# A change to a kernel

A Trainium2 kernel in Tile for eight cores. Each change is traced through the code before it is run; then its result is given, and at the end why.

## The inputs

From the reference program:

~~~python
D_MODEL = 1024
BATCH = 1
SEQ = 2048
DEPTH = 1
CHUNK = 64
ROPE_THETA = 10000.0
EPS = 1e-6
NEG_INF = -1e30
ATT_HEAD_DIM = 64
ATT_WIDTH = D_MODEL // 2
ATT_HEADS = ATT_WIDTH // ATT_HEAD_DIM
ATT_KV_HEADS = ATT_HEADS // 4
ATT_GROUP = ATT_HEADS // ATT_KV_HEADS
KV_WIDTH = ATT_KV_HEADS * ATT_HEAD_DIM
WINDOW = 128
WINDOW_CHUNKS = WINDOW // CHUNK
WIN_KEYS = WINDOW_CHUNKS * CHUNK
HGRN_WIDTH = D_MODEL - ATT_WIDTH
HGRN_EXPAND = 128
HGRN_HEADS = HGRN_WIDTH // HGRN_EXPAND
HGRN_HEAD_K = HGRN_EXPAND
HGRN_HEAD_V = HGRN_WIDTH // HGRN_HEADS
D_MIX = ATT_WIDTH + HGRN_WIDTH
_IN_SIZES = (ATT_WIDTH, KV_WIDTH, KV_WIDTH, ATT_WIDTH,
             HGRN_WIDTH, HGRN_WIDTH, HGRN_WIDTH, HGRN_WIDTH)
P_IN = int(sum(_IN_SIZES))
SPLIT_POINTS = tuple(int(v) for v in np.cumsum(_IN_SIZES)[:-1])
kernel_name = "hybrid_swa_sink_hgrn2_block"
_drawn_inputs = setup_float32
def setup_float32(seed: int = 0) -> dict:
    key = jax.random.key(0)
    ks = jax.random.split(key, 8)
    x = jax.random.normal(ks[0], (BATCH, SEQ, D_MODEL), jnp.float32)
    w_norm_pre = 1.0 + 0.01 * jax.random.normal(ks[1], (DEPTH, D_MODEL), jnp.float32)
    w_in = jax.random.normal(ks[2], (DEPTH, D_MODEL, P_IN), jnp.float32) * D_MODEL ** -0.5
    attn_sinks = 0.5 * jax.random.normal(ks[3], (DEPTH, ATT_HEADS), jnp.float32)
    hgrn_lb = 0.1 * jax.random.normal(ks[4], (DEPTH + 1, HGRN_WIDTH), jnp.float32)
    hgrn_norm = 1.0 + 0.01 * jax.random.normal(ks[5], (DEPTH, HGRN_HEAD_V), jnp.float32)
    w_out = jax.random.normal(ks[6], (DEPTH, D_MIX, D_MODEL), jnp.float32) * D_MIX ** -0.5
    w_norm_post = 1.0 + 0.01 * jax.random.normal(ks[7], (DEPTH, D_MODEL), jnp.float32)
    return {"x": x, "w_norm_pre": w_norm_pre, "w_in": w_in, "attn_sinks": attn_sinks,
            "hgrn_lb": hgrn_lb, "hgrn_norm": hgrn_norm, "w_out": w_out,
            "w_norm_post": w_norm_post}
def setup_float32(seed=0):
    import zlib
    import numpy as np
    out = dict(_drawn_inputs(seed))
    spreads = {}
    factors = {'w_norm_pre': 3.397, 'attn_sinks': 64.0, 'hgrn_norm': 37.797, 'w_norm_post': 46.243}
    for name, (base, spread) in spreads.items():
        noise = np.random.default_rng([zlib.crc32(name.encode()), seed]).standard_normal(out[name].shape)
        drawn = base * np.exp(spread * noise) if base else spread * noise
        out[name] = __import__('jax').numpy.asarray(drawn.astype(out[name].dtype))
    for name, factor in factors.items():
        out[name] = (out[name] * factor).astype(out[name].dtype)
    return out
def setup_inputs():
    return {k: jnp.asarray(v).astype(jnp.bfloat16) for k, v in setup_float32(0).items()}
~~~

## The kernel

This version passes the check below.

~~~python
import ml_dtypes
import numpy as np
import concourse.bass as bass
from concourse import mybir
from concourse.replica_groups import get_cc_xor_peer_info
BF = mybir.dt.bfloat16
F32 = mybir.dt.float32
ACT = mybir.ActivationFunctionType
OP = mybir.AluOpType
AX = mybir.AxisListType
GROUPS = [list(range(8))]
EPS = 1e-6
QA, KA, VA, ZA, QR, FR, IR, ZR = 0, 512, 640, 768, 1280, 1792, 2304, 2816
def input_shard_spec():
    return {}
def _tables():
    bf = ml_dtypes.bfloat16
    ident = np.eye(128, dtype=np.float32)
    rot = np.zeros((128, 128), np.float32)
    for b in (0, 64):
        for d in range(32):
            rot[b + d + 32, b + d] = -1.0
            rot[b + d, b + d + 32] = 1.0
    mats = np.concatenate([ident, rot], axis=1).astype(bf)
    inv = 10000.0 ** (-np.arange(32, dtype=np.float64) / 32)
    pos = np.arange(-64, 2048, dtype=np.float64)
    ang = np.tile(inv, 4)[:, None] * pos[None, :]
    cs = np.stack([np.cos(ang), np.sin(ang)], axis=1).astype(np.float32).astype(bf)
    m = (np.arange(128)[None, :] >= np.arange(128)[:, None]).astype(np.float32)
    rk = np.zeros((8, 4), np.float32)
    rk[0] = -1e30
    return mats, cs, m, rk
def kernel(tc, ins, outs):
    nc = tc.nc
    out = outs[0]
    mats_np, cs_np, m_np, rk_np = _tables()
    mats_d = nc.inline_tensor(mats_np, name="cmats")
    cs_d = nc.inline_tensor(cs_np, name="ccs")
    m_d = nc.inline_tensor(m_np, name="cmask")
    rk_d = nc.inline_tensor(rk_np, name="crank")
    with (
        tc.sbuf_pool(name="sb", bufs=1) as sb,
        tc.sbuf_pool(name="wk", bufs=2) as wk,
        tc.psum_pool(name="pj", bufs=4) as pj,
        tc.psum_pool(name="tp", bufs=2) as tp,
        tc.psum_pool(name="ms", bufs=2) as ms,
    ):
        mats = sb.tile([128, 2, 128], BF, name="mats")
        nc.scalar.dma_start(out=mats[:], in_=mats_d[:].rearrange("p (a b) -> p a b", a=2))
        ident, rotm = (mats[:, i, :] for i in range(2))
        vecs = sb.tile([128, 24], BF, name="vecs")
        pid = nc.sync.partition_id()
        x = ins["x"][0]
        xin = sb.tile([128, 2, 1024], BF, name="xin")
        xh_t = sb.tile([64, 1024], BF, name="xh_t")
        xh = xh_t[:, :]
        dg = sb.tile([128, 3, 128], BF, name="dg")
        for t in range(2):
            nc.sync.dma_start(out=xin[:, t, :], in_=x[bass.ds(pid * 256 + t * 128, 128), :])
        with nc.allow_non_contiguous_dma(reason="small vectors"):
            nc.sync.dma_start(out=vecs[:, 0:8], in_=ins["w_norm_pre"][0].rearrange("(k p) -> p k", p=128))
        wi = ins["w_in"][0].rearrange("(k p) c -> p k c", p=128)
        wo = ins["w_out"][0]
        def load_w(c0, n, name):
            t = sb.tile([128, 8, n], BF, name=name)
            nc.sync.dma_start(out=t[:], in_=wi[:, :, c0 : c0 + n])
            return t
        wf = sb.tile([128, 8, 512], BF, name="wf")
        for half in range(2):
            nc.sync.dma_start(out=wf[:, :, 256 * half : 256 * half + 256], in_=wi[:, :, FR + 256 * half : FR + 256 * half + 256])
            if half == 0:
                nc.sync.dma_start(out=xh[0:64, :], in_=x[bass.ds((pid * 256 + 1984) % 2048, 64), :])
        with nc.allow_non_contiguous_dma(reason="small vectors"):
            for a in range(2):
                nc.sync.dma_start(out=vecs[:, 8 + 4 * a : 12 + 4 * a], in_=ins["hgrn_lb"][a].rearrange("(h p) -> p h", p=128))
        wi_ = load_w(IR, 512, "wi_")
        cs = sb.tile([128, 2, 320], BF, name="cs")
        nc.sync.dma_start(out=cs[:], in_=cs_d[:, :, bass.ds(pid * 256, 320)])
        rk = sb.tile([128, 4], F32, name="rk")
        nc.sync.dma_start(out=rk[:], in_=rk_d[bass.ds(pid, 1), :].flatten().partition_broadcast(128))
        wkv = load_w(KA, 256, "wkv")
        m_sb = sb.tile([128, 128], F32, name="m_sb")
        nc.sync.dma_start(out=m_sb[:], in_=m_d[:])
        sink_b = sb.tile([128, 8], BF, name="sink_b")
        nc.sync.dma_start(out=sink_b[:], in_=ins["attn_sinks"][0].partition_broadcast(128))
        with nc.allow_non_contiguous_dma(reason="small vectors"):
            nc.sync.dma_start(out=vecs[:, 16:17], in_=ins["hgrn_norm"].rearrange("a p -> p a"))
        wq = load_w(QA, 512, "wq")
        wqr = load_w(QR, 512, "wqr")
        wzr = load_w(ZR, 512, "wzr")
        xc = sb.tile([128, 2, 512], BF, name="xc")
        wpc = sb.tile([128, 512], BF, name="wpc")
        wza = sb.tile([128, 8, 512], BF, name="wza")
        wout = sb.tile([128, 8, 1024], BF, name="wout")
        wpost = sb.tile([128, 1024], BF, name="wpost")
        warm = sb.tile([128, 512], BF, name="warm")
        nc.vector.memset(warm[:], 1.0)
        neghalf = sb.tile([128, 4], F32, name="neghalf")
        nc.gpsimd.memset(neghalf[:], -0.5)
        ss = sb.tile([128, 3, 2], F32, name="ss")
        nc.gpsimd.memset(ss[:], 1.0)
        scmask = sb.tile([128, 512], BF, name="scmask")
        nc.gpsimd.memset(scmask[:], 1.0)
        nc.gpsimd.memset(scmask[:].rearrange("p (c l) -> p c l", l=64)[:, :, 0:1], 0.0)
        kblk = sb.tile([128, 2, 2, 320], BF, name="kblk")
        nc.gpsimd.memset(kblk[:], 0.0)
        at = sb.tile([128, 2, 4, 128], BF, name="at")
        nc.gpsimd.memset(at[:], 0.0)
        mask_i = sb.tile([128, 4, 128], mybir.dt.int32, name="mask_i")
        vf = sb.tile([128, 24], F32, name="vf")
        hT = sb.tile([128, 8, 320], BF, name="hT")
        rs = sb.tile([128, 3], F32, name="rs")
        mq = sb.tile([128, 3], F32, name="mq")
        wpre = vf[:, 0:8].unsqueeze(2)
        lbd = sb.tile([128, 4], F32, name="lbd")
        lb = sb.tile([128, 4], F32, name="lb")
        olb = sb.tile([128, 4], F32, name="olb")
        sg = sb.tile([128, 2, 4, 128], F32, name="sg")
        lf = sb.tile([128, 2, 4, 128], F32, name="lf")
        kk = sb.tile([128, 2, 4, 128], BF, name="kk")
        ek = sb.tile([128, 2, 4, 128], BF, name="ek")
        kd = sb.tile([128, 2, 4, 128], BF, name="kd")
        eq = sg
        dec = sb.tile([128, 2, 4, 2], F32, name="dec")
        glast = sb.tile([128, 2, 4, 2], F32, name="glast")
        i_sb = sb.tile([128, 2, 512], BF, name="i_sb")
        kb = sb.tile([128, 320], BF, name="kb")
        k1 = sb.tile([128, 320], BF, name="k1")
        k2 = sb.tile([128, 320], BF, name="k2")
        v_sb = sb.tile([128, 4, 128], BF, name="v_sb")
        kdt = sb.tile([128, 2, 4, 128], BF, name="kdt")
        s1 = sb.tile([128, 4, 128], F32, name="s1")
        s2 = sb.tile([128, 4, 128], F32, name="s2")
        c1 = sb.tile([128, 4], F32, name="c1")
        d01 = sb.tile([128, 4], F32, name="d01")
        dtot = sb.tile([128, 4], F32, name="dtot")
        msg = sb.tile([128, 8, 66], BF, name="msg")
        ev1 = sb.tile([128, 8, 66], BF, name="ev1")
        msg2 = sb.tile([128, 8, 64], BF, name="msg2")
        ev2 = sb.tile([128, 8, 64], BF, name="ev2")
        pm = sb.tile([128, 7], F32, name="pm")
        nc.gpsimd.memset(msg2[:, 0, :], 0.0)
        st = sb.tile([128, 7, 64], F32, name="st")
        sinkf = sb.tile([128, 8], F32, name="sinkf")
        nsink = sb.tile([128, 8], F32, name="nsink")
        qd = sb.tile([128, 2, 4, 128], BF, name="qd")
        qT = sb.tile([128, 2, 4, 128], BF, name="qT")
        mx = sb.tile([128, 2, 8], F32, name="mx")
        negm = sb.tile([128, 2, 8], F32, name="negm")
        rsum = sb.tile([128, 2, 8], F32, name="rsum")
        P = sb.tile([128, 2, 8, 128], BF, name="P")
        PT = sb.tile([128, 2, 8, 128], BF, name="PT")
        sza = sb.tile([128, 2, 4, 128], BF, name="sza")
        gzr = sb.tile([128, 2, 512], BF, name="gzr")
        cat = sb.tile([128, 8, 256], BF, name="cat")
        hsv = sb.tile([128, 1], F32, name="hsv")
        T = sb.tile([128, 2, 4, 128], BF, name="T")
        osb = sb.tile([128, 1024], BF, name="osb")
        got = sb.tile([128, 7, 1024], BF, name="got")
        osc = sb.tile([64, 2, 1024], BF, name="osc")
        goc = sb.tile([128, 7, 1024], BF, name="goc")
        cosb, sinb = cs[:, 0, :], cs[:, 1, :]
        o = out[0].rearrange("(r t p) c -> r t p c", t=2, p=128)
        def tok(t):
            return slice(64 + 128 * t, 192 + 128 * t)
        def proj_f(w, t, mid=None, at_=2):
            ps = pj.tile([128, 4, 128], F32, name="ps")
            for m in range(4):
                if m == at_ and mid:
                    mid()
                for k in range(8):
                    nc.tensor.matmul(ps[:, m, :], w[:, k, m * 128 : m * 128 + 128], hT[:, k, tok(t)], start=(k == 0), stop=(k == 7))
            return ps
        def proj_t(w, t, mid=None):
            ps = pj.tile([128, 512], F32, name="ps")
            for k in range(8):
                if k == 4 and mid:
                    mid()
                nc.tensor.matmul(ps[:], hT[:, k, tok(t)], w[:, k, :], start=(k == 0), stop=(k == 7))
            return ps
        def bc(v, n=128):
            return v.unsqueeze(2).to_broadcast([128, 4, n])
        def flat(v):
            return v.rearrange("p a b -> p (a b)")
        def quad(v):
            return v.rearrange("p (a b) -> p a b", a=4)
        def gate(t):
            for h in range(4):
                nc.vector.tensor_scalar(sg[:, t, h, :], sg[:, t, h, :], olb[:, h : h + 1], lb[:, h : h + 1], OP.mult, OP.add)
            nc.vector.tensor_scalar(kk[:, t], sg[:, t], -1.0, 1.0, OP.mult, OP.add)
        def cumlog(t):
            lff = flat(lf[:, t])
            nc.vector.tensor_tensor_scan(lff, scmask[:], lff, 0.0, OP.mult, OP.add)
            Gv = lf[:, t].rearrange("p h (c l) -> p h c l", l=64)
            nc.vector.tensor_copy(glast[:, t].unsqueeze(3), Gv[:, :, :, 63:64])
            nc.vector.tensor_tensor(Gv[:, :, 0, :], Gv[:, :, 0, :], bc(glast[:, t, :, 0], 64), OP.subtract)
        def kd_transposes(t):
            pt = tp.tile([128, 4, 128], BF, name="pt")
            for h in range(4):
                nc.tensor.transpose(pt[:, h, :], kd[:, t, h, :], ident)
            return pt
        def local_state(t):
            u = ms.tile([128, 4, 128], F32, name="mps")
            for h in range(4):
                nc.tensor.matmul(u[:, h, :], kdt[:, t, h, :], i_sb[:, t, h * 128 : h * 128 + 128], start=True, stop=True)
            return u
        def rope_a(t, ps):
            qb = wk.tile([128, 4, 128], BF, name="qb")
            nc.scalar.copy(qb[:], ps[:])
            t1 = wk.tile([128, 4, 128], BF, name="t1")
            t2 = wk.tile([128, 4, 128], BF, name="t2")
            nc.vector.tensor_tensor(t1[:], qb[:], cosb[:, tok(t)].unsqueeze(1).to_broadcast([128, 4, 128]), OP.mult)
            nc.vector.tensor_tensor(t2[:], qb[:], sinb[:, tok(t)].unsqueeze(1).to_broadcast([128, 4, 128]), OP.mult)
            return t1, t2
        def rope_b(t, t1, t2):
            pr_ = ms.tile([128, 4, 128], F32, name="mps")
            if t == 0:
                nc.tensor.matmul(flat(pr_[:]), ident, flat(t1[:]), start=True, stop=False)
            nc.tensor.matmul(flat(pr_[:]), rotm, flat(t2[:]), start=(t == 1), stop=True)
            if t == 0:
                nc.scalar.copy(qT[:, t], pr_[:])
            else:
                nc.vector.tensor_tensor(qT[:, t], pr_[:], t1[:], OP.add)
        def scores(t, jj):
            sc = pj.tile([128, 4, 128], F32, name="ps")
            for j2 in range(2):
                j = 2 * jj + j2
                for c in range(2):
                    k0 = 128 * t + 64 * c
                    keys = kblk[:, j // 2, :, k0 : k0 + 128]
                    dst = sc[64 * c : 64 * c + 64, 2 * j2 : 2 * j2 + 2, :]
                    if c == 0:
                        keys = keys.rearrange("p i (b l) -> p i b l", b=2)[:, :, ::-1, :]
                        dst = dst.rearrange("p i (b l) -> p i b l", b=2)
                    nc.tensor.matmul(dst, qT[:, t, j, 64 * c : 64 * c + 64], keys, start=True, stop=True)
            return sc
        def halo_mask(sc):
            nc.scalar.activation(sc[0:64, :, 64:128], sc[0:64, :, 64:128], ACT.Identity, bias=rk[0:64, 0:1])
        def row_max(t, jj, sc):
            us = slice(4 * jj, 4 * jj + 4)
            nc.vector.tensor_reduce(mx[:, t, us], sc[:], AX.X, OP.max)
            nc.vector.scalar_tensor_tensor(negm[:, t, us], mx[:, t, us], -0.125, nsink[:, us], OP.mult, OP.min)
        def exps(t, jj, sc):
            for q in range(4):
                u = 4 * jj + q
                nc.scalar.activation(P[:, t, u, :], sc[:, q, :], ACT.Exp, scale=0.125, bias=negm[:, t, u : u + 1], accum_out=rsum[:, t, u : u + 1])
        def denominators(t):
            es = wk.tile([128, 8], F32, name="es")
            nc.vector.tensor_tensor(es[:], sinkf[:], negm[:, t], OP.add)
            nc.scalar.activation(es[:], es[:], ACT.Exp)
            return es
        def normalise(t, es, eng):
            nc.vector.tensor_tensor(es[:], es[:], rsum[:, t], OP.add)
            nc.vector.reciprocal(es[:], es[:])
            for us in (slice(0, 4), slice(4, 8)):
                eng.tensor_tensor(P[:, t, us, :], P[:, t, us, :], bc(es[:, us]), OP.mult)
        def p_transposes(t):
            pt = tp.tile([128, 8, 128], BF, name="pt")
            for q in range(8):
                nc.tensor.transpose(pt[:, q, :], P[:, t, q, :], ident)
            return pt
        def p_copy(t, pt):
            (nc.vector.tensor_copy if t == 0 else nc.scalar.copy)(PT[:, t], pt[:])
        def pv(t):
            PTv = PT[:, t].rearrange("p (j i) l -> p i j l", j=4)
            po = ms.tile([128, 4, 128], F32, name="mps")
            for c in range(2):
                for s in range(2):
                    for i in range(2):
                        nc.tensor.matmul(
                            po[64 * i : 64 * i + 64, 2 * s : 2 * s + 2, 64 * c : 64 * c + 64],
                            v_sb[:, 2 * t + c, 64 * s : 64 * s + 64],
                            PTv[:, i, 2 * s : 2 * s + 2, 64 * c : 64 * c + 64],
                            start=True,
                            stop=True,
                        )
            return po
        def pv_cat(t, po, ls):
            ts_ = slice(128 * t + ls.start, 128 * t + ls.stop)
            nc.vector.scalar_tensor_tensor(cat[:, 0:4, ts_], po[:, :, ls], 0.5, sza[:, t, :, ls], OP.mult, OP.mult)
        def z_tanh(ps):
            th = wk.tile([128, 512], F32, name="yw")
            nc.scalar.activation(th[:], ps, ACT.Tanh, scale=0.5)
            return th
        def z_mul(dst, th, ps):
            nc.vector.scalar_tensor_tensor(dst, th[:], 1.0, ps, OP.add, OP.mult)
        def intra(t):
            pa = ms.tile([128, 4, 128], F32, name="mps")
            for h in range(4):
                nc.tensor.matmul(pa[:, h, :], kd[:, t, h, :], qd[:, t, h, :], start=True, stop=True)
            nc.vector.copy_predicated(at[:, t], mask_i[:], pa[:])
        def hgrn_mm(t):
            po = pj.tile([128, 4, 128], F32, name="ps")
            for h in range(4):
                nc.tensor.matmul(po[:, h, :], at[:, t, h, :], i_sb[:, t, h * 128 : h * 128 + 128], start=True, stop=False)
                nc.tensor.matmul(po[:, h, :], qd[:, t, h, :], T[:, t, h, :], start=False, stop=True)
            return po
        def hgrn_stat(t, po):
            o2 = wk.tile([128, 4], F32, name="o2")
            for h in range(4):
                junk = wk.tile([128, 512], BF, name="junk")
                nc.scalar.activation(junk[:, 0:128], po[:, h, :], ACT.Square, accum_out=o2[:, h : h + 1])
            r4 = wk.tile([128, 4], F32, name="r4")
            ms4 = wk.tile([128, 4], F32, name="ms4")
            nc.gpsimd.tensor_scalar(ms4[:], o2[:], 1.0 / 128, EPS, OP.mult, OP.add)
            nc.gpsimd.tensor_tensor(r4[:], ms4[:], neghalf[:], OP.pow)
            return r4
        def hgrn_norm(t, po, r4):
            hr = wk.tile([128, 4, 128], BF, name="hr")
            for h in range(4):
                nc.vector.scalar_tensor_tensor(hr[:, h, :], po[:, h, :], r4[:, h : h + 1], gzr[:, t, h * 128 : h * 128 + 128], OP.mult, OP.mult)
            return hr
        def hgrn_cat(t, hr):
            pt = tp.tile([128, 4, 128], BF, name="pt")
            for h in range(4):
                nc.tensor.transpose(pt[:, h, :], hr[:, h, :], ident)
            for h in (0, 2):
                nc.scalar.activation(cat[:, 4 + h : 6 + h, 128 * t : 128 * t + 128], pt[:, h : h + 2], ACT.Copy, scale=hsv[:])
        pieces = ((0, 512), (512, 256), (768, 256))
        def out_mm(t, n, py, ks):
            c0, w = pieces[n]
            for k in ks:
                nc.tensor.matmul(py[:, 0:w], cat[:, k, 128 * t : 128 * t + 128], wout[:, k, c0 : c0 + w], start=(k == 0), stop=(k == 7))
        def out_sq(n, py, y2):
            junk = wk.tile([128, 512], BF, name="junk")
            w = pieces[n][1]
            nc.scalar.activation(junk[:, 0:w], py[:, 0:w], ACT.Square, scale=1.0 / 32, accum_out=y2[:, n : n + 1])
        def out_w(n, py, yw):
            c0, w = pieces[n]
            nc.vector.tensor_tensor(yw[:, c0 : c0 + w], py[:, 0:w], wpost[:, c0 : c0 + w], OP.mult)
        def post(yr, yw):
            yn = wk.tile([128, 512], BF, name="yn")
            nc.scalar.activation(yn[:], yw[:, 512:1024], ACT.Copy, scale=yr[:])
            nc.vector.scalar_tensor_tensor(osb[:, 0:512], yw[:, 0:512], yr[:], xin[:, 0, 0:512], OP.mult, OP.add)
            nc.vector.tensor_tensor(osb[:, 512:1024], yn[:], xin[:, 0, 512:1024], OP.add)
        def half_mm(c, n, py, ks, order):
            for k in ks:
                for h in range(2):
                    c0 = 512 * h + 256 * n
                    nc.tensor.matmul(
                        py[64 * h : 64 * h + 64, 0:256],
                        cat[:, k, 128 + 64 * c : 192 + 64 * c],
                        wout[:, k, c0 : c0 + 256],
                        start=(k == order[0]),
                        stop=(k == order[7]),
                    )
        def half_sq(n, py, y2):
            junk = wk.tile([128, 512], BF, name="junk")
            nc.scalar.activation(junk[:, 0:256], py[:, 0:256], ACT.Square, scale=1.0 / 32, accum_out=y2[:, n : n + 1])
        def half_w(n, py, yw):
            cs_ = slice(256 * n, 256 * n + 256)
            nc.vector.tensor_tensor(yw[:, cs_], py[:, 0:256], wpc[:, cs_], OP.mult)
        def half_first(y2):
            u = wk.tile([128, 1], F32, name="yu")
            nc.vector.tensor_copy(u[64:128, :], y2[0:64, 0:1])
            nc.vector.tensor_scalar(u[64:128, :], u[64:128, :], y2[64:128, 0:1], EPS, OP.add, OP.add)
            return u
        def half_rstd(u, y2):
            v = wk.tile([64, 1], F32, name="yv")
            nc.vector.tensor_scalar(v[:], y2[64:128, 1:2], u[64:128, :], None, OP.add)
            ln = wk.tile([64, 1], F32, name="ln1")
            nc.scalar.activation(ln[:], y2[0:64, 1:2], ACT.Ln, bias=v[:])
            yr = wk.tile([128, 1], F32, name="yr2")
            nc.scalar.activation(yr[0:64, :], ln[:], ACT.Exp, scale=-0.5)
            nc.scalar.activation(yr[64:128, :], ln[:], ACT.Exp, scale=-0.5)
            return yr
        def half_out(c, yr, yw):
            yn = wk.tile([128, 512], BF, name="yn")
            nc.vector.tensor_scalar(yn[:], yw, yr[:], None, OP.mult)
            for h in range(2):
                hp = slice(64 * h, 64 * h + 64)
                nc.vector.tensor_tensor(osc[:, c, 512 * h : 512 * h + 512], yn[hp, :], xc[hp, c, :], OP.add)
        def gather():
            def rows(i, ranks):
                if i == 0:
                    return o[ranks, 0].rearrange("r p c -> p r c")
                return o[ranks, 1][:, 64 * i - 64 : 64 * i, :].rearrange("r p c -> p r c")
            parts = [(osb[:], got[:])] + [(osc[:, c, :], goc[64 * c : 64 * c + 64]) for c in range(2)]
            with tc.collective(replica_groups=GROUPS, shared_outs=[got[:], goc[:]], sems=21, stream="gather") as cc:
                for arm in tc.SwitchCoreId([mybir.EngineType.Pool, mybir.EngineType.SP], n=128):
                    rank = arm.logical % 8
                    if rank == 0:
                        cc.wait_entry_barrier(synchronizes=[])
                        for i, (mine, theirs) in enumerate(parts):
                            nc.sync.dma_start(out=rows(i, slice(0, 1)), in_=mine.unsqueeze(1))
                            for ranks in (((1,), (2,), (4,), (5,), (6,), (3, 7)), ((1, 2), (4, 5, 6), (3, 7)), ((1, 2), (4, 5, 6), (3, 7)))[i]:
                                step = ranks[1] - ranks[0] if len(ranks) > 1 else 1
                                for r in ranks:
                                    back = get_cc_xor_peer_info(arm.logical ^ r, r, node_id_4=arm.node_id_4)
                                    cc.wait_inc(cc.sems[7 * i + r - 1], back.peer_dma_mask.bit_count(), acquire=[theirs[:, r - 1]])
                                nc.sync.dma_start(out=rows(i, slice(ranks[0], ranks[-1] + 1, step)), in_=theirs[:, ranks[0] - 1 : ranks[-1] : step, :])
                    else:
                        peer = get_cc_xor_peer_info(arm.logical, rank, node_id_4=arm.node_id_4)
                        for i, (mine, theirs) in enumerate(parts):
                            cc.remote_dma(
                                theirs[:, rank - 1, :],
                                mine,
                                remote_sem=cc.sems[7 * i + rank - 1],
                                pid=peer.peer_pid,
                                routing_id=peer.peer_routing_id,
                                dma_engine_mask=peer.peer_dma_mask,
                            )
        def state_scan():
            nc.vector.tensor_tensor(pm[:, 1:7], ev1[:, 1:7, 64], ev1[:, 1:7, 65], OP.add)
            nc.scalar.copy(msg2[:, 1, :], ev1[:, 0, 0:64])
            for r in range(1, 7):
                prev = ev1[:, 0, 0:64] if r == 1 else st[:, r, :]
                nxt = msg2[:, 7, :] if r == 6 else st[:, r + 1, :]
                nc.vector.scalar_tensor_tensor(nxt, prev, pm[:, r : r + 1], ev1[:, r, 0:64], OP.mult, OP.add)
                if r in (3, 5):
                    rs_ = slice(2, 5) if r == 3 else slice(5, 7)
                    nc.scalar.copy(msg2[:, rs_, :], st[:, rs_, :])
        def state_T0():
            start = quad(ev2[:].rearrange("p r v -> p (r v)"))
            nc.vector.tensor_tensor(T[:, 0], start, bc(dec[:, 0, :, 0]), OP.mult)
        def state_T1():
            start = quad(ev2[:].rearrange("p r v -> p (r v)"))
            nc.gpsimd.tensor_tensor(s2[:], start, bc(d01[:]), OP.mult)
            nc.gpsimd.tensor_tensor(T[:, 1], s2[:], s1[:], OP.add)
        E = mybir.EngineType
        with tc.manual_schedule(engines={E.PE, E.Activation, E.DVE, E.Pool}):
            wps = pj.tile([128, 512], F32, name="ps")
            for _ in range(12):
                nc.tensor.matmul(wps[:], warm[:, 0:128], warm[:], start=True, stop=True)
            nc.scalar.preload_act_table_set("sigmoid_and_others")
            def x_square(t):
                xt, n = (xin[:, t, :], 128) if t < 2 else (xh, 64)
                j1 = wk.tile([128, 512], BF, name="junk")
                nc.scalar.activation(j1[0:n], xt[0:n, 0:512], ACT.Square, accum_out=ss[0:n, t, 0:1])
                j2 = wk.tile([128, 512], BF, name="junk2")
                nc.vector.scalar_tensor_tensor(j2[0:n], xt[0:n, 512:1024], 1.0, xt[0:n, 512:1024], OP.mult, OP.mult, accum_out=ss[0:n, t, 1:2])
            def x_rstd(t):
                nc.vector.tensor_scalar(mq[:, t : t + 1], ss[:, t, 0:1], ss[:, t, 1:2], 1024 * EPS, OP.add, OP.add)
                nc.gpsimd.tensor_tensor(rs[:, t : t + 1], mq[:, t : t + 1], neghalf[:, 0:1], OP.pow)
            def x_diag(t):
                nc.vector.tensor_scalar(dg[:, t, :], ident, rs[:, t : t + 1], None, OP.mult)
            def x_transposes(t):
                xt, n = (xin[:, t, :], 128) if t < 2 else (xh, 64)
                pa = ms.tile([128, 3, 128], F32, name="mps")
                pb = tp.tile([128, 4, 128], F32, name="pt")
                pc = tp.tile([128, 1, 128], F32, name="pt")
                for k in range(8):
                    dst = pb[:, k, 0:n] if k < 4 else pc[:, 0, 0:n] if k == 4 else pa[:, k - 5, 0:n]
                    nc.tensor.matmul(dst, xt[0:n, k * 128 : k * 128 + 128], dg[0:n, t, 0:n], start=True, stop=True)
                c0 = 64 + 128 * t if t < 2 else 0
                for k in range(5, 8):
                    nc.scalar.activation(hT[:, k, c0 : c0 + n], pa[:, k - 5, 0:n], ACT.Copy, scale=vf[:, k : k + 1])
                nc.vector.tensor_tensor(hT[:, 0:4, c0 : c0 + n], pb[:, :, 0:n], wpre[:, 0:4].to_broadcast([128, 4, n]), OP.mult)
                nc.vector.tensor_scalar(hT[:, 4, c0 : c0 + n], pc[:, 0, 0:n], vf[:, 4:5], None, OP.mult)
            x_square(0)
            x_rstd(0)
            x_square(1)
            nc.vector.tensor_scalar(vf[:, 0:8], vecs[:, 0:8], 32.0, None, OP.mult)
            x_diag(0)
            x_rstd(1)
            x_transposes(0)
            x_diag(1)
            x_square(2)
            x_rstd(2)
            x_diag(2)
            ps0 = proj_f(wf, 0, lambda: x_transposes(1))
            nc.vector.tensor_copy(vf[:, 8:16], vecs[:, 8:16])
            nc.vector.tensor_tensor(lbd[:], vf[:, 8:12], vf[:, 12:16], OP.subtract)
            nc.scalar.activation(lb[:], lbd[:], ACT.Sigmoid)
            nc.scalar.activation(olb[:], lbd[:], ACT.Sigmoid, scale=-1.0)
            for t in range(2):
                ps = proj_f(wf, 1) if t else ps0
                nc.scalar.activation(sg[:, t], ps[:], ACT.Sigmoid)
                gate(t)
            x_transposes(2)
            nc.gpsimd.tensor_copy(mask_i[:], m_sb[:].unsqueeze(1).to_broadcast([128, 4, 128]))
            nc.gpsimd.tensor_scalar(hsv[:], vecs[:, 16:17], 0.5, None, OP.mult)
            nc.gpsimd.tensor_copy(sinkf[:], sink_b[:])
            nc.gpsimd.tensor_scalar(nsink[:], sink_b[:], -1.0, None, OP.mult)
            nc.scalar.preload_act_table_set("natural_log_exp_and_others")
            for t in range(2):
                nc.scalar.activation(lf[:, t], sg[:, t], ACT.Ln)
                cumlog(t)
            ps = proj_t(wi_, 0)
            nc.scalar.copy(i_sb[:, 0, :], ps[:])
            nc.scalar.activation(ek[:, 0], lf[:, 0], ACT.Exp, scale=-1.0)
            nc.scalar.activation(dec[:, 0], glast[:, 0], ACT.Exp)
            nc.gpsimd.tensor_tensor(kd[:, 0], kk[:, 0], ek[:, 0], OP.mult)
            ps = proj_t(wi_, 1)
            nc.scalar.copy(i_sb[:, 1, :], ps[:])
            ps = pj.tile([128, 320], F32, name="ps")
            for k in range(8):
                nc.tensor.matmul(ps[:], wkv[:, k, 0:128], hT[:, k, :], start=(k == 0), stop=(k == 7))
            nc.scalar.copy(kb[:], ps[:])
            nc.scalar.activation(ek[:, 1], lf[:, 1], ACT.Exp, scale=-1.0)
            nc.scalar.activation(dec[:, 1], glast[:, 1], ACT.Exp)
            nc.vector.tensor_tensor(kd[:, 1], kk[:, 1], ek[:, 1], OP.mult)
            nc.vector.tensor_tensor(k1[:], kb[:], cosb, OP.mult)
            nc.vector.tensor_tensor(k2[:], kb[:], sinb, OP.mult)
            psv = pj.tile([128, 4, 128], F32, name="ps")
            ptk = [None, None]
            for n, c in enumerate((64, 192, 0)):
                blk = psv[64:128, 0, :] if c == 0 else psv[:, n + 1, :]
                for k in range(8):
                    nc.tensor.matmul(blk, hT[:, k, c : c + (128 if c else 64)], wkv[:, k, 128:256], start=(k == 0), stop=(k == 7))
                if n == 1:
                    ptk[0] = kd_transposes(0)
                    nc.scalar.copy(kdt[:, 0], ptk[0][:])
                    nc.scalar.preload_act_table_set("exp_and_others")
            ptk[1] = kd_transposes(1)
            nc.vector.tensor_copy(kdt[:, 1], ptk[1][:])
            nc.gpsimd.tensor_tensor(c1[:], dec[:, 0, :, 1], dec[:, 1, :, 0], OP.mult)
            nc.gpsimd.tensor_tensor(d01[:], dec[:, 0, :, 0], c1[:], OP.mult)
            nc.gpsimd.tensor_tensor(dtot[:], d01[:], dec[:, 1, :, 1], OP.mult)
            dt2 = dtot[:].unsqueeze(2).to_broadcast([128, 4, 2])
            hi, lo = (msg[:, :, n : n + 1].rearrange("p (h b) o -> p h (b o)", h=4) for n in (64, 65))
            nc.gpsimd.tensor_copy(hi, dt2)
            nc.gpsimd.tensor_tensor(lo, dt2, hi, OP.subtract)
            u0 = local_state(0)
            nc.vector.tensor_tensor(s1[:], u0[:], bc(c1[:]), OP.mult)
            nc.scalar.copy(v_sb[:, 1::2, :], psv[:, 1:3, :])
            nc.scalar.copy(v_sb[0:64, 0::2, :], psv[0:64, 1:3, :])
            nc.scalar.copy(v_sb[64:128, 0::2, :], psv[64:128, 0:2, :])
            nc.scalar.activation(eq[:, 0], lf[:, 0], ACT.Exp)
            nc.scalar.activation(eq[:, 1], lf[:, 1], ACT.Exp)
            u1 = local_state(1)
            nc.vector.tensor_tensor(s2[:], u1[:], s1[:], OP.add)
            nc.vector.tensor_tensor(
                msg[:, :, 0:64].rearrange("p (h b) v -> p h b v", h=4),
                s2[:].rearrange("p h (b v) -> p h b v", b=2),
                dec[:, 1, :, 1:2].unsqueeze(3).to_broadcast([128, 4, 2, 64]),
                OP.mult,
            )
            def mid_k():
                pr_ = ms.tile([128, 320], F32, name="mps")
                nc.tensor.matmul(pr_[:], ident, k1[:], start=True, stop=False)
                nc.tensor.matmul(pr_[:], rotm, k2[:], start=False, stop=True)
                for s in range(2):
                    hp = slice(64 * s, 64 * s + 64)
                    nc.scalar.copy(kblk[hp, s, s, :], pr_[hp, :])
                kr.append(pr_)
            kr = []
            ps = proj_f(wq, 0, mid_k)
            t1, t2 = rope_a(0, ps)
            for s in range(2):
                nc.scalar.copy(kblk[64 * (1 - s) : 64 * (1 - s) + 64, s, 1 - s, :], kr[0][64 * s : 64 * s + 64, :])
            with tc.collective(replica_groups=GROUPS, shared_outs=[ev1[:], ev2[:]], sems=2) as cc:
                got1, got2 = cc.sems
                inc = cc.remote_dma_broadcast_einops(ev1[:], msg[:], remote_sem=got1, rearrange="R P S F -> S P R F")
                cc.wait_inc(got1, inc, acquire=[ev1[:]])
                nc.vector.tensor_copy(wza[0:1, 0, 0:1], t2[0:1, 0, 0:1])
                nc.sync.dma_start(out=wza[:, :, 0:256], in_=wi[:, :, ZA : ZA + 256])
                ps = proj_f(wqr, 0, lambda: rope_b(0, t1, t2), 3)
                state_scan()
                inc = cc.remote_dma_broadcast_einops(ev2[:], msg2[:], remote_sem=got2, rearrange="R P S F -> S P R F")
                cc.wait_inc(got2, inc, acquire=[ev2[:]])
            nc.vector.tensor_tensor(qd[:, 0], ps[:], eq[:, 0], OP.mult)
            sc0, sc1 = scores(0, 0), scores(0, 1)
            halo_mask(sc0)
            halo_mask(sc1)
            row_max(0, 0, sc0)
            exps(0, 0, sc0)
            row_max(0, 1, sc1)
            state_T0()
            nc.vector.tensor_copy(wza[0:1, 0, 256:257], T[0:1, 0, 0, 0:1])
            nc.vector.tensor_copy(wout[0:1, 0, 0:1], T[0:1, 0, 0, 0:1])
            nc.vector.tensor_copy(wpost[0:1, 0:1], T[0:1, 0, 0, 0:1])
            nc.vector.tensor_copy(wpc[:, 0:1], T[:, 0, 0, 0:1])
            nc.vector.tensor_copy(xc[:, :, 0:1], T[:, 0, 0:2, 0:1])
            nc.sync.dma_start(out=wza[:, :, 256:512], in_=wi[:, :, ZA + 256 : ZA + 512])
            nc.sync.dma_start(out=wout[:], in_=wo.rearrange("(k p) c -> p k c", p=128))
            nc.sync.dma_start(out=wpost[:], in_=ins["w_norm_post"][0].partition_broadcast(128))
            for h in range(2):
                nc.sync.dma_start(out=wpc[64 * h : 64 * h + 64, :], in_=ins["w_norm_post"][0][512 * h : 512 * h + 512].partition_broadcast(64))
            for c in range(2):
                for h in range(2):
                    nc.sync.dma_start(out=xc[64 * h : 64 * h + 64, c, :], in_=x[bass.ds(pid * 256 + 128 + 64 * c, 64), 512 * h : 512 * h + 512])
            psz = proj_t(wzr, 0)
            intra(0)
            exps(0, 1, sc1)
            es0 = denominators(0)
            ps = proj_f(wq, 1)
            normalise(0, es0, nc.gpsimd)
            po0 = hgrn_mm(0)
            u1, u2 = rope_a(1, ps)
            th = z_tanh(psz[:])
            r40 = hgrn_stat(0, po0)
            z_mul(gzr[:, 0, :], th, psz[:])
            ps = proj_f(wqr, 1, lambda: rope_b(1, u1, u2), 3)
            nc.vector.tensor_tensor(qd[:, 1], ps[:], eq[:, 1], OP.mult)
            hr = hgrn_norm(0, po0, r40)
            sc = []
            p0 = p_transposes(0)
            psz = proj_f(wza, 0, lambda: sc.extend((scores(1, 0), scores(1, 1))))
            sc0, sc1 = sc
            row_max(1, 0, sc0)
            exps(1, 0, sc0)
            row_max(1, 1, sc1)
            p_copy(0, p0)
            intra(1)
            th = z_tanh(flat(psz[:]))
            exps(1, 1, sc1)
            es1 = denominators(1)
            z_mul(flat(sza[:, 0]), th, flat(psz[:]))
            state_T1()
            psz1 = proj_t(wzr, 1, lambda: (pv_cat(0, pv(0), slice(0, 128)), hgrn_cat(0, hr)))
            th = z_tanh(psz1[:])
            normalise(1, es1, nc.vector)
            po1 = hgrn_mm(1)
            r41 = hgrn_stat(1, po1)
            z_mul(gzr[:, 1, :], th, psz1[:])
            y2 = wk.tile([128, 3], F32, name="y2")
            yw = sg[:, 0:2].rearrange("p t h l -> p (t h l)")
            pys = [pj.tile([128, 512], F32, name="ps") for _ in range(3)]
            for n in range(3):
                out_mm(0, n, pys[n], range(8))
            out_sq(0, pys[0], y2)
            out_w(0, pys[0], yw)
            hr = hgrn_norm(1, po1, r41)
            out_sq(1, pys[1], y2)
            out_w(1, pys[1], yw)
            out_sq(2, pys[2], y2)
            out_w(2, pys[2], yw)
            yb = wk.tile([128, 1], F32, name="yb")
            nc.gpsimd.tensor_scalar(yb[:], y2[:, 0:1], y2[:, 1:2], EPS, OP.add, OP.add)
            nc.gpsimd.tensor_tensor(yb[:], yb[:], y2[:, 2:3], OP.add)
            yr = wk.tile([128, 1], F32, name="yr")
            nc.gpsimd.tensor_tensor(yr[:], yb[:], neghalf[:, 0:1], OP.pow)
            pt1 = p_transposes(1)
            p_copy(1, pt1)
            post(yr, yw)
            psa = proj_f(wza, 1, lambda: hgrn_cat(1, hr), 1)
            halves = (slice(0, 64), slice(64, 128))
            th = wk.tile([128, 512], F32, name="yw")
            for ls in halves:
                nc.scalar.activation(quad(th[:])[:, :, ls], psa[:, :, ls], ACT.Tanh, scale=0.5)
            for ls in halves:
                nc.vector.scalar_tensor_tensor(sza[:, 1, :, ls], quad(th[:])[:, :, ls], 1.0, psa[:, :, ls], OP.add, OP.mult)
            nc.scalar.preload_act_table_set("natural_log_exp_and_others")
            order = [4, 5, 6, 7, 0, 1, 2, 3]
            pa = [pj.tile([128, 512], F32, name="ps") for _ in range(2)]
            half_mm(0, 0, pa[0], order[0:4], order)
            po = pv(1)
            for ls in halves:
                pv_cat(1, po, ls)
            half_mm(0, 1, pa[1], order[0:4], order)
            pb = [pj.tile([128, 512], F32, name="ps") for _ in range(2)]
            half_mm(1, 0, pb[0], order[0:4], order)
            half_mm(0, 0, pa[0], order[4:8], order)
            half_mm(0, 1, pa[1], order[4:8], order)
            half_mm(1, 1, pb[1], order[0:4], order)
            y2 = [wk.tile([128, 2], F32, name="y2c") for _ in range(2)]
            ywc = [wk.tile([128, 512], BF, name="ywc") for _ in range(2)]
            half_mm(1, 0, pb[0], order[4:8], order)
            half_mm(1, 1, pb[1], order[4:8], order)
            half_sq(0, pa[0], y2[0])
            half_w(0, pa[0], ywc[0][:])
            half_sq(1, pa[1], y2[0])
            u = half_first(y2[0])
            half_w(1, pa[1], ywc[0][:])
            yr = half_rstd(u, y2[0])
            half_w(0, pb[0], ywc[1][:])
            half_sq(0, pb[0], y2[1])
            u = half_first(y2[1])
            half_out(0, yr, ywc[0][:])
            half_sq(1, pb[1], y2[1])
            yr = half_rstd(u, y2[1])
            half_w(1, pb[1], ywc[1][:])
            half_out(1, yr, ywc[1][:])
            gather()
~~~

## The check

Each version is built for the chip and then run in the instruction-level simulator with its race detector on. The run must end, and the outputs must be finite and agree with the reference within bounds. A version can fail by a data race, a semaphore race, a deadlock, NaN or inf, wrong values, a read of memory that it has not written, or a refusal by the build. The simulator fills memory that was never written with NaN and refuses most reads of bytes that still belong to an earlier tile. Tile gives a tile its slot at its first write; tiles of one tag take their slots in the order in which the code first writes them, while other ready work may be reordered; a deadlock over slots is found when the kernel is built.

## Change 1, to the kernel above

~~~diff
--- before.py
+++ after.py
@@ -260,7 +260,11 @@
                 nc.tensor.transpose(pt[:, q, :], P[:, t, q, :], ident)
             return pt
         def p_copy(t, pt):
-            (nc.vector.tensor_copy if t == 0 else nc.scalar.copy)(PT[:, t], pt[:])
+            if t == 0:
+                nc.vector.tensor_copy(PT[:, t], pt[:])
+            else:
+                nc.scalar.copy(PT[:, t, 0:4], pt[:, 0:4])
+                nc.vector.tensor_copy(PT[:, t, 4:8], pt[:, 4:8])
         def pv(t):
             PTv = PT[:, t].rearrange("p (j i) l -> p i j l", j=4)
             po = ms.tile([128, 4, 128], F32, name="mps")
@@ -618,9 +622,8 @@
             out_w(2, pys[2], yw)
             yb = wk.tile([128, 1], F32, name="yb")
             nc.gpsimd.tensor_scalar(yb[:], y2[:, 0:1], y2[:, 1:2], EPS, OP.add, OP.add)
-            nc.gpsimd.tensor_tensor(yb[:], yb[:], y2[:, 2:3], OP.add)
             yr = wk.tile([128, 1], F32, name="yr")
-            nc.gpsimd.tensor_tensor(yr[:], yb[:], neghalf[:, 0:1], OP.pow)
+            nc.gpsimd.scalar_tensor_tensor(yr[:], y2[:, 2:3], yb[:], neghalf[:, 0:1], OP.add, OP.pow)
             pt1 = p_transposes(1)
             p_copy(1, pt1)
             post(yr, yw)
@@ -649,16 +652,16 @@
             half_mm(1, 0, pb[0], order[4:8], order)
             half_mm(1, 1, pb[1], order[4:8], order)
             half_sq(0, pa[0], y2[0])
-            half_w(0, pa[0], ywc[0][:])
             half_sq(1, pa[1], y2[0])
             u = half_first(y2[0])
+            yr = half_rstd(u, y2[0])
+            half_w(0, pa[0], ywc[0][:])
             half_w(1, pa[1], ywc[0][:])
-            yr = half_rstd(u, y2[0])
+            half_sq(0, pb[0], y2[1])
+            half_out(0, yr, ywc[0][:])
             half_w(0, pb[0], ywc[1][:])
-            half_sq(0, pb[0], y2[1])
+            half_sq(1, pb[1], y2[1])
             u = half_first(y2[1])
-            half_out(0, yr, ywc[0][:])
-            half_sq(1, pb[1], y2[1])
             yr = half_rstd(u, y2[1])
             half_w(1, pb[1], ywc[1][:])
             half_out(1, yr, ywc[1][:])
~~~

### Trace

1. The diff, in order.
 - `p_copy`: for t == 1 the single scalar copy of `PT[:, 1]` becomes a scalar copy of blocks 0:4 and a vector copy of blocks 4:8. It touches PSUM tag `pt` (pool tp, 2 slots) and SBUF `PT`.
 - `yb`/`yr`: two Pool instructions become one `nc.gpsimd.scalar_tensor_tensor` with in0 `y2[:, 2:3]`, scalar `yb[:]`, in1 `neghalf[:, 0:1]`, operators add then pow.
 - Tail: `half_rstd` for c = 0 moves ahead of both `half_w` calls. `half_sq(0, pb[0], ...)`, `half_out(0, ...)`, `half_w(0, pb[0], ...)` and `half_sq(1, pb[1], ...)` change places. Tags touched include `junk`, `yu`, `yv`, `ln1`, `yr2`, `yn`, `y2c` and `ywc`.

2. `p_copy`, the PSUM side. `pt` is [128, 8, 128] BF, 8·128·2 = 2048 bytes, exactly one bank. Blocks 0:4 are bytes 0–1023 and blocks 4:8 bytes 1024–2047 of the same bank, all four quadrants. Can ScalarE and VectorE read that bank at once? The Trainium skill's PSUM page says two engines on one bank × quadrant collide, reads against reads included. Its remedy is ordering by bank. The kernel is inside `tc.manual_schedule`, which fixes instruction order on PE, Activation, DVE and Pool; the semaphores still come from Tile, whose bank tracker serialises any same-bank pair of two engines within a tensor. Both reads name one tile, so the later vector copy waits for the scalar copy. The unchanged code relies on the same mechanism: `out_sq` (ACT) and later `out_w` (DVE) both read `py`. The two-reader case is therefore ordered.

3. `p_copy`, the SBUF side. Destinations are `PT[:, 1, 0:4]` and `PT[:, 1, 4:8]`, disjoint, together all 8 blocks. `pv(1)` reads `PTv[:, i, 2s:2s+2, ...]` over both halves and so depends on both writers. Slices drop no dimension: [128, 4, 128] on both sides. BF reads from PSUM are legal for both engines.

4. Does the split add a cycle? ACT order: copy, then `post`'s `yn`. DVE order: after `out_w(2)`, the copy, then `post`. The vector copy waits on PE transposes and the ACT copy; neither waits on later DVE work. `p_transposes(1)` needs `P` from `normalise(1, es1, nc.vector)`, earlier on DVE. No cycle.

5. The Pool instruction. Value: (y2[2] + yb) ** -0.5, where yb = y2[0] + y2[1] + EPS. The old pair gave the same sum and power; operand order within the add does not matter. Shapes: all [128, 1]. `y2[:, 2:3]` is written by `out_sq(2, ...)` through `accum_out`; `yb` by the preceding Pool `tensor_scalar`; `neghalf` by a memset. All are SBUF F32, so Pool's exclusion from PSUM is not met.

6. Is the form legal on Pool? In the printed kernel, `scalar_tensor_tensor` is issued only from `nc.vector`; Pool is seen with `tensor_scalar`, `tensor_tensor`, `tensor_copy` and `memset`. Pow is accepted on Pool as a `tensor_tensor` operator. The Trainium skill does not say whether GpSimd carries `scalar_tensor_tensor`; its GPSIMD page describes a software table of loadable kernels and two read streams, and [P, 1] scalars already go to Pool in `tensor_scalar(yb[:], y2[:, 0:1], y2[:, 1:2], ...)`. No printed line refuses it; this remains an open risk. Same-core partitions are used, and the `yb` read-after-write gets Tile's dependency.

7. Tail, names. First `half_rstd(u, y2[0])` needs `y2[0][:, 0:2]`, both written by `half_sq(0)` and `half_sq(1)` before it, and `u` from `half_first`. `half_out(0, yr, ywc[0])` follows both `half_w` writes of columns 0:256 and 256:512. For c = 1, `half_first(y2[1])` follows `half_sq(0, pb[0], y2[1])`, and `half_rstd` follows `half_sq(1)`. The name `yr` is consumed by `half_out(0)` before rebinding.

8. Tail, slots (bufs 2). `yu`, `yv`, `ln1`, `yr2`: two each in the tail, with `yr2` pairing c = 0, 1. `yn`: one in `post`, then two; the third waits for `post`'s read, an earlier DVE instruction. `junk` rotates on ACT alone. Cycle check: DVE stalls at `half_out(0)` on ACT's two Exps, which wait on DVE's `v` and ACT's `half_sq(1)`. ACT's `half_sq(0, pb[0])` is independent. ACT's second Ln waits on DVE `v`, after `half_out(0)`. No circle.

9. PSUM in the tail: `half_sq` and `half_w` share `pa`/`pb` banks, now with the ACT reads first in more cases; each pair is one tile and is serialised. `pj` has no new tile, so its four slots are unaffected.

10. Weighing: dependencies, slots and values close. The riskiest access is the two-engine read of one `pt` bank, closed by the per-tile bank ordering. The unresolved point is the Pool `scalar_tensor_tensor`, which would fail at build. The forecast is a pass, with refusal by the build as the main alternative.

Verdict before the run: it passes the check (chance of passing: 77 in 100).

### Result

The version was refused by the build.

~~~text
ValueError: I-943: Engine Pool is invalid for TensorScalarPtr instruction. Must be DVE. A scalar_tensor_tensor runs only on the Vector engine (DVE), and the compiler refuses the program. Use nc.vector.scalar_tensor_tensor
~~~

## Trying a fix

Step 6 left this open as a risk. The message's I-943 names `TensorScalarPtr` on Pool, "Must be DVE": that is the new `nc.gpsimd.scalar_tensor_tensor(yr[:], ...)`, the only such call on `nc.gpsimd`. The repair has to keep the fusion in one Pool instruction of a form that the kernel already issues there.

~~~diff
--- before.py
+++ after.py
@@ -624,5 +624,5 @@
             nc.gpsimd.tensor_scalar(yb[:], y2[:, 0:1], y2[:, 1:2], EPS, OP.add, OP.add)
             yr = wk.tile([128, 1], F32, name="yr")
-            nc.gpsimd.scalar_tensor_tensor(yr[:], y2[:, 2:3], yb[:], neghalf[:, 0:1], OP.add, OP.pow)
+            nc.gpsimd.tensor_scalar(yr[:], y2[:, 2:3], yb[:], neghalf[:, 0:1], OP.add, OP.pow)
             pt1 = p_transposes(1)
             p_copy(1, pt1)
~~~

Every operand is [128, 1], so `neghalf[:, 0:1]` serves as the second per-partition scalar of a `tensor_scalar`, the form that the `yb` line above already runs on Pool with two F32 pointer scalars. The value (y2[2] + yb) ** -0.5 and the dependencies stay. New is `OP.pow` inside a Pool `tensor_scalar`; the kernel shows it there only in `tensor_tensor`. The `p_copy` split and the reordered tail, hidden so far by the refusal, remain smaller risks. Chance of passing: 82 in 100.

The patched version was refused by the build.

~~~text
AssertionError: tensor_scalar on nc.gpsimd: op0=add and op1=pow must each be one of bypass, add, subtract, mult, max, min, is_equal, is_gt, is_ge, is_le, is_lt, the Pool engine's TENSOR_SCALAR op set (neuron-cc: NCC_IXCG966 "Instruction engine check failed (Pool)"; a bit-vector op pair is a Vector-engine-only form there, NCC_IBIR766). not_equal and the bit-vector ops run on nc.vector.tensor_scalar; divide, pow, mod and abs_max on neither engine's tensor_scalar
~~~

### A second try, on top of the first

The first fault is gone: I-943 no longer appears. The patch fell short, because the form it chose is refused too. The new message names op0=add and op1=pow of the `tensor_scalar` on `nc.gpsimd`, the patched `yr` line; its list for Pool has add but no pow, and it puts pow on neither engine's `tensor_scalar`. The other uses of `OP.pow`, in `x_rstd` and `hgrn_stat`, are `nc.gpsimd.tensor_tensor`, which built in the passing kernel. A `tensor_tensor` carries one operator, so `y2[:, 2:3]` has to be added in an instruction before the power. The `yb` line has already spent its two operators on `y2[:, 1:2]` and EPS. The fused Pool line of the change is thus itself the fault: the repair supplies a separate add and a `tensor_tensor` power, while the `p_copy` split and the tail order stay.

~~~diff
--- before.py
+++ after.py
@@ -624,5 +624,6 @@
             nc.gpsimd.tensor_scalar(yb[:], y2[:, 0:1], y2[:, 1:2], EPS, OP.add, OP.add)
             yr = wk.tile([128, 1], F32, name="yr")
-            nc.gpsimd.tensor_scalar(yr[:], y2[:, 2:3], yb[:], neghalf[:, 0:1], OP.add, OP.pow)
+            nc.gpsimd.tensor_tensor(yb[:], yb[:], y2[:, 2:3], OP.add)
+            nc.gpsimd.tensor_tensor(yr[:], yb[:], neghalf[:, 0:1], OP.pow)
             pt1 = p_transposes(1)
             p_copy(1, pt1)
~~~

Both Pool instructions stand in this form in the version that passes, so the build accepts them and the value is unchanged. The in-place add on `yb` touches the same partitions, and no tile is added. What remains is what the refusals hid: the two readers of one `pt` bank, ordered through their tile, and the moved tail, where `u` and `yr` are used before each name is bound again. Neither shows a cycle or a missing write. Chance of passing: 92 in 100.

The patched version passed the check.

The run confirms the build's acceptance and the simulated outcome of the whole, which was not run on a chip; no run tested the `p_copy` split or the tail order alone. The patch cures the fault for the check and gives up the fused `yr` instruction, one hunk of three. The first try's "two F32 pointer scalars" is false: the `yb` line has one, `y2[:, 1:2]`; EPS is an immediate.

## Why change 1 failed

The deciding rule comes from the build's message: a `scalar_tensor_tensor` runs on the Vector engine only, whatever its operands, shapes or order. Before the change, these lines kept to it by using `tensor_scalar` and `tensor_tensor` on Pool.

The first try met a second rule, again from a message. Pool's `tensor_scalar` does not take pow as an operator, and neither does the Vector engine's. The passing kernel has pow on Pool only as the one operator of a `tensor_tensor`, so the add has to come in an instruction of its own.

On a chip. The build refuses this version, so no program exists and nothing reaches a chip.

The trace in hindsight. Step 6 went wrong. It noticed that "`scalar_tensor_tensor` is issued only from `nc.vector`", then set the point aside with "No printed line refuses it; this remains an open risk". Step 10 turned that into a pass, although it named a refusal by the build as the main alternative. The lack of a printed refusal was taken as leave to use the form on Pool.

The passing code gave a pointer: each of its `scalar_tensor_tensor` calls is on `nc.vector`, while Pool arithmetic is spelled with `tensor_scalar` and `tensor_tensor`, even where, as with `yb` and `yr`, fusing would have saved an instruction. That is evidence, not proof. The accepted `tensor_scalar(yb[:], y2[:, 0:1], y2[:, 1:2], ...)` shows nothing about a form that adds a second tensor, nor, as the first try found, about another operator such as pow.

Of the deciding steps, 2, 4 and 8 hold: the patched version keeps the `p_copy` split and the reordered tail. The value worked out in step 5 is the one that the restored pair gives.

To carry over. When a change issues a `scalar_tensor_tensor`, check that the engine carries that instruction: this build accepts it on the Vector engine only, whatever the operands. Check the operators of the form put in its place as well: pow is refused in a `tensor_scalar`, though Pool takes it in a `tensor_tensor`.
